# A change to a kernel

A Trainium2 kernel in raw Bass. Each change is traced through the code before it is run; then its result is given, and at the end why.

## The inputs

From the reference program:

~~~python
D_MODEL = 1024
BATCH = 1
SEQ = 1024
DEPTH = 1
HEAD_DIM = 64
GDN_HEADS = 6
GDN_DIM = GDN_HEADS * HEAD_DIM
GDN_CONV = 4
GDN_CHUNK = 64
NSA_HEADS = 6
NSA_KV_HEADS = 2
NSA_GROUP = NSA_HEADS // NSA_KV_HEADS
NSA_DIM = NSA_HEADS * HEAD_DIM
NSA_KV_DIM = NSA_KV_HEADS * HEAD_DIM
CMP_STRIDE = 16
CMP_LEN = 2 * CMP_STRIDE
SEL_BLOCK = 64
SEL_TOPK = 8
WINDOW = 512
Q_BLOCK = 128
CONV_CH = 256
CONV_WIDTH = 31
MIX_DIM = GDN_DIM + NSA_DIM + CONV_CH
D_FF = 2816
FFN_CONV = 3
ROPE_THETA = 10000.0
EPS = 1e-6
NEG = -1e30
FORCE = 1e4
SPLIT_SIZES = (GDN_DIM, GDN_DIM, GDN_DIM, GDN_DIM, GDN_HEADS, GDN_HEADS,
               NSA_DIM, NSA_KV_DIM, NSA_KV_DIM, NSA_KV_DIM, NSA_KV_DIM, NSA_KV_DIM, NSA_KV_DIM,
               3 * NSA_HEADS, 2 * CONV_CH)
IN_DIM = sum(SPLIT_SIZES)
kernel_name = "hybrid_gdn_nsa_conformer_block"
_drawn_inputs = setup_inputs
def setup_inputs(seed: int = 0) -> dict:
    key = jax.random.key(seed)
    ks = jax.random.split(key, 26)
    f32 = jnp.float32
    nrm = lambda k, shape, sc: jax.random.normal(k, shape, f32) * sc
    gain = lambda k, n: 1.0 + 0.05 * jax.random.normal(k, (DEPTH, n), f32)
    dt = jnp.exp(jax.random.uniform(ks[10], (DEPTH, GDN_HEADS), f32, math.log(1e-3), math.log(1e-1)))
    return {
        "x": jax.random.normal(ks[0], (BATCH, SEQ, D_MODEL), f32),
        "positions": (jnp.arange(SEQ, dtype=jnp.int32)[None, :]
                      + jax.random.randint(ks[1], (BATCH, 1), 0, SEQ, dtype=jnp.int32)),
        "norm_mix_pre": gain(ks[2], D_MODEL),
        "norm_mix_post": gain(ks[3], D_MODEL),
        "norm_ffn_pre": gain(ks[4], D_MODEL),
        "norm_ffn_post": gain(ks[5], D_MODEL),
        "w_in": nrm(ks[6], (DEPTH, D_MODEL, IN_DIM), D_MODEL ** -0.5),
        "w_out": nrm(ks[7], (DEPTH, MIX_DIM, D_MODEL), MIX_DIM ** -0.5),
        "gdn_conv_w": nrm(ks[8], (DEPTH, GDN_CONV, 3 * GDN_DIM), GDN_CONV ** -0.5),
        "gdn_a_log": jnp.log(jax.random.uniform(ks[9], (DEPTH, GDN_HEADS), f32, 1.0, 16.0)),
        "gdn_dt_bias": dt + jnp.log(-jnp.expm1(-dt)),
        "gdn_norm_g": gain(ks[11], HEAD_DIM),
        "nsa_cmp_wk": nrm(ks[12], (DEPTH, CMP_LEN, HEAD_DIM, HEAD_DIM), (CMP_LEN * HEAD_DIM) ** -0.5),
        "nsa_cmp_wv": nrm(ks[13], (DEPTH, CMP_LEN, HEAD_DIM, HEAD_DIM), (CMP_LEN * HEAD_DIM) ** -0.5),
        "nsa_cmp_pe_k": nrm(ks[14], (DEPTH, CMP_LEN, HEAD_DIM), 0.02),
        "nsa_cmp_pe_v": nrm(ks[15], (DEPTH, CMP_LEN, HEAD_DIM), 0.02),
        "cc_dw_w": nrm(ks[16], (DEPTH, CONV_WIDTH, CONV_CH), CONV_WIDTH ** -0.5),
        "cc_dw_b": nrm(ks[17], (DEPTH, CONV_CH), 0.02),
        "cc_ln_g": gain(ks[18], CONV_CH),
        "cc_ln_b": nrm(ks[19], (DEPTH, CONV_CH), 0.02),
        "ffn_w_up": nrm(ks[20], (DEPTH, D_MODEL, 2 * D_FF), D_MODEL ** -0.5),
        "ffn_conv_w": nrm(ks[21], (DEPTH, FFN_CONV, 2 * D_FF), FFN_CONV ** -0.5),
        "ffn_w_down": nrm(ks[22], (DEPTH, D_FF, D_MODEL), D_FF ** -0.5),
    }
def setup_inputs(seed=0):
    import zlib
    import numpy as np
    out = dict(_drawn_inputs(seed))
    spreads = {}
    factors = {'nsa_cmp_pe_k': 22.322, 'nsa_cmp_pe_v': 4.584, 'cc_dw_b': 3.027, 'cc_ln_b': 5.28}
    for name, (base, spread) in spreads.items():
        noise = np.random.default_rng([zlib.crc32(name.encode()), seed]).standard_normal(out[name].shape)
        drawn = base * np.exp(spread * noise) if base else spread * noise
        out[name] = __import__('jax').numpy.asarray(drawn.astype(out[name].dtype))
    for name, factor in factors.items():
        out[name] = (out[name] * factor).astype(out[name].dtype)
    return out
~~~

## The kernel

This version passes the check below. Parts that the changes do not touch are left out, as marked.

~~~python
import math
from contextlib import ExitStack
import numpy as np
import concourse.bass as bass
from concourse import mybir
F32 = mybir.dt.float32
BF16 = mybir.dt.bfloat16
I32 = mybir.dt.int32
F32R = mybir.dt.float32r
ACT = mybir.ActivationFunctionType
ALU = mybir.AluOpType
AX = mybir.AxisListType
P = 128
S = 1024
D = 1024
NT = S // P
KD = D // P
HD = 64
GH = 6
GDIM = GH * HD
CH = 64
NH = 6
# ... lines 23 to 33 left out
DFF = 2816
NF = DFF // P
EPS = 1e-6
# ... lines 37 to 51 left out
PIECE_USE = [1 + PIECE_SEM[:n].count(c) for n, c in enumerate(PIECE_SEM)]
# ... lines 53 to 59 left out
class Regions:
    def __init__(self, arena):
        self.arena = arena
    def view(self, at, shape, dtype=F32):
# ... lines 64 to 67 left out
        if len(shape) > 1:
            names = " ".join(f"d{i}" for i in range(len(shape)))
            v = v.rearrange(f"p ({names}) -> p {names}", **{f"d{i}": n for i, n in enumerate(shape)})
# ... lines 71 to 78 left out
        self.sem, self.n = sem, 0
# ... lines 80 to 85 left out
SPLIT_W = 1.0 / 64
def inv_freq():
    return (1.0 / (np.float32(THETA) ** (np.arange(0, HD, 2, dtype=np.float32) / np.float32(HD)))).astype(np.float32)
PC_GMIX, PC_GFFN, PC_GCONV, PC_CCW, PC_CCB, PC_LNG, PC_LNB, PC_GNG = 0, 8, 16, 52, 114, 116, 118, 120
PC_FCONV, PC_PEK, PC_PEV = 128, 128 + 3 * 2 * NF, 128 + 3 * 2 * NF + CLEN
# ... lines 91 to 124 left out
def ring(sizes, ends):
    at, places, after = 0, [], []
    for i, (n, r) in enumerate(sizes):
# ... lines 128 to 132 left out
        old = [k for k, p in enumerate(places) if p < at + n and at < p + sizes[k][0]]
        places.append(at)
        after.append(old[-1] if old else None)
        at += n
    return places, after
WO_EARLY = 5
THREADS = {
    "i": [("I0",), ("I1",), ("I2",), ("I3",), ("I4",)],
    "g": sum(map(gdn_prepare, range(NT)), []),
    "c": sum(map(gdn_scan, range(NT)), []),
    "s": nsa_scores(),
    "r": sum(map(nsa_ranks, range(NT)), []),
    "t": sum(nsa_blocks("NT"), []),
    "v": sum((x + [("Nu",) + group] for x, group in zip(nsa_blocks("NV"), GROUPS)), []),
    "o": sum(([("Nc2", t), ("Nb", t, 1), ("Nc3", t), ("Nb", t, 0), ("No", t)] for t in range(NT)), []),
    "w": [("WO", c) for c in range(KD)],
    "m": [("WM", t) for t in range(3)],
    "p": [("WP", k) for k in range(WO_EARLY)],
}
ORDER = (
    "gsgggiisggiiisgsssgsssssgtsssgvsvssssggtssssggstssgvsrsgvsgosoogstssvggvvsvsgsstsstsggsosssvvvgstsgt"
    "sosssvvvgrosssgogcssoggsccscttggsssscvvgsttssvgcsgscssgvsvttggcvvtggoscssgsvvttsggvvvssossgttssggssv"
    "rvtsgosooggvvgstssgccvvttssgvtsscggvvvttgsssgcvvtsggcotsgsvsvttsggrvvvcgcsogsgtctsssggvvgttccvggosgo"
    "occggvvcctgsstssggcsgsgrrsrrrsvgvttsvggcsrvtvtsggcvcvcrsggrttvcgsvvtrtggsssocggvctssgcsvccvvsttgsgos"
    "gcvvsstggsstsgvostggssscsgvvvsggosgosgsrrtrtgsggcgvvgrttcsggsgvvrrrttggcvcggssrcgvvssttggvvrgssttggc"
    "cvgssvggvosgttccsggccvvttsscgvvttgvovstsgvtgcovvgggccsttggcsvvvgsoggstsoggssctsgsggssgvvrrggrttssgvr"
    "vttccggvrrvvttsgccvvttgsrgccvvttsgsvvrtgvstocsgrvtgsgcvsggsvtctsggsvvgttsvggsosgcsvvtostggsvvttsggvv"
    "scgostggsscsosgrrvvcsttggvvrrsttgrsvvrttscggvvrstvtgccssgcvvcrsrgcttsggvvttggcsvtvvsggocvssgtstggccg"
    "vvsggttggvvgvotcssvggttcgvcvttsoggvmsvgtvstooggscvcccvgttsgsvvtctgvtsvtswcvtvvtcwvtvtvctvtcvwvttcvwv"
    "vccocwcccwcmpppmwwopp"
)
_next = {name: iter(steps) for name, steps in THREADS.items()}
MIX = [next(_next[name]) for name in ORDER]
assert not any(list(left) for left in _next.values())
HT = NT // 2
LATE = {
    "n_cv": ("prow_zeroed", 1),
    "n_ou": ("pos_zeroed", 1),
    "qkv_st": ("prow_in", 224),
    "qk_in0": ("pos_in", 64),
    "kc_hi": ("rope_arg", 2),
    "kc_lo": ("pool_own", 4),
    "qk_in1": ("w_gate", 128),
    "wo_mm": ("cm_done", 18),
    "v_tp": ("h_tp", 8),
    "up_mm": ("tm_done", 16),
    "dn_mm": ("kT_done", 8),
    "dn_t": ("cc_tp", 8),
    "wo_hi": ("w_hi", 28),
    "w_sq": ("ssq", 16),
    "w_ln": ("rms", 8),
    "w_rs": ("tap0", 9),
    "v_sq": ("qkv_ready", 9),
    "v_ln": ("z_out", 3),
    "v_rs": ("kT_out", 8),
    "v_hi": ("h_hi", 8),
    "up_hi": ("w_hi", 36),
# ... lines 190 to 195 stand in the diff
    "ap_hi": ("rope_tab", 2),
    "ap_lo": ("rot", 40),
    "w_y": ("h_scaled", 8),
    "v_hn": ("v_hn", 0),
    "wo_lv": ("conv_done", 9),
    "wo_used": ("b_dm", 16),
    "up_c1": ("rot_mul", 16),
    "up_conv": ("up_conv", 0),
    "f_y": ("cc_ag", 8),
    "wo_lo": ("w_lo", 28),
    "x1": ("h_lo", 8),
    "v_lo": ("rot", 32),
    "up_lo": ("w_lo", 33),
    "up_prod": ("ident_ready", 2),
    "dn_lo": ("w_lo", 77),
    "fin": ("h_lo", 16),
    "wo_st0": ("w_st0", 160),
    "wo_st1": ("w_st1", 112),
    "xr_in0": ("x_in0", 32),
    "xr_in1": ("x_in1", 32),
    "xr_in2": ("gmix_in", 16),
    "up_st0": ("x_in2", 32),
    "up_st1": ("x_in3", 32),
    "up_st2": ("w_gate", 192),
    "dn_st0": ("w_st0", 224),
    "dn_st1": ("w_st1", 176),
    "dn_st2": ("w_st2", 112),
    "dn_st3": ("w_st3", 64),
    "x1r0": ("x_in0", 80),
    "x1r1": ("x_in1", 80),
    "x1r2": ("gpost_in", 32),
    "x1r3": ("gp_in", 32),
}
def build(nc, a, out, scratch, qkv_mid):
    ctx = ExitStack()
    with ctx:
        sem_names = {}
        def sem(name):
            if name not in sem_names:
                sem_names[name] = ctx.enter_context(nc.semaphore(name))
            return sem_names[name]
        def late(name, value=0):
            early, base = LATE[name]
            return sem(early), base + value
        arena_at = -(-nc.sbuf_base // 32) * 32
        arena = ctx.enter_context(nc.sbuf_tensor("arena", [P, 53200], F32))
        R = Regions(arena)
        def shaped(t, shape):
            names = " ".join(f"d{i}" for i in range(len(shape)))
            return t[:, :].rearrange(f"p ({names}) -> p {names}", **{f"d{i}": n for i, n in enumerate(shape)})
        def rounded(name, at, shape):
            return shaped(nc.alloc_sbuf_tensor_at(name, [P, math.prod(shape)], F32R, offset=arena_at + 4 * at), shape)
        def plain(name, at, shape):
            return shaped(nc.alloc_sbuf_tensor_at(name, [P, math.prod(shape)], F32, offset=arena_at + 4 * at), shape)
        psum = ctx.enter_context(nc.psum_tensor("psum", [P, 8, 512], F32))
# ... lines 251 to 318 left out
        eps_w = small([1])
        stat_a = small([NT * GH])
        stat_b = small([NT * GH])
        assert at[0] <= 53200 - 2 * HT * P
# ... lines 323 to 325 left out
        ssq = small([NT])
# ... lines 327 to 338 left out
        ident_r, causal_r, far_r = [rounded(name, 39008 + P * n, [P]) for n, name in enumerate(("ident_r", "causal_r", "far_r"))]
# ... lines 340 to 386 left out
        mix_p = [rounded(f"mix_p{c}", w, [KD, P]) for c, w in enumerate(mixp_at)]
# ... lines 388 to 397 left out
        Xc, Tc = Drhs, qg
        Sbd = mix1([3, P])
        p_area = m1[0]
        p_size = 16384 - m1[0]
        p_at, p_after = ring([((key_blocks(t, kind)[1] - key_blocks(t, kind)[0]) * P, t >= 4) for t, kind, _ in GROUPS
                              for _ in range(GRP)], (p_size, p_size + 5 * 768))
        m1[0] = 24576
        vn = mix1([GH, HD])
        on = mix1([GH, HD])
        sq2 = mix1([GH, HD])
        vcbd = mix1([3, P])
        ptc = mix1([3, P])
        assert m1[0] <= 26624
        ck_cos, ck_sin, ck = [vn.rearrange("p h d -> p (h d)")[:, P * c:P * c + HD] for c in range(3)]
        cv = on.rearrange("p h d -> p (h d)")[:, 0:HD]
        ck_rows = [slice(CH * kv, CH * kv + NCMP) for kv in range(KV)]
        kct = rounded("kct", 24576 + 2 * GDIM, [2, HD])
        kctf = plain("kctf", 24576 + 2 * GDIM, [2 * HD])
        kdec = [mix2([GH, HD]) for _ in range(2)]
        nwq = [mix2([3, 4, CH])]
        assert m2[0] <= 44128
        def mix2r(name, shape):
            mix2(shape)
            return rounded(name, m2[0] - math.prod(shape), shape)
        m2[0] = 27776
        qstk = [mix2r(f"qstk{kv}", [GRP, P]) for kv in range(KV)]
        assert m2[0] <= 28672
        m2[0] = 20480
        pt = [mix2([GRP, P]) for _ in range(2)]
        mix2([2 * GDIM])
        ot = mix2([GRP, P])
        assert m2[0] <= 22528
        m2[0] = 22528
        uu = [mix2([GH, HD]) for _ in range(2)]
        nwq.append(mix2([3, 4, CH]))
        QTc = [mix2([GH, CH])]
        assert m2[0] <= 24576
        m2[0] = 46176
        QTc.append(mix2([GH, CH]))
        csc = mix2([NH, CH])
        oacc = mix2([NH, HD])
        otmp = mix2([NH, HD])
        cmpg = mix2([NSLC, NSLC])
        cmpe = mix2([NSLC, NSLC])
        assert m2[0] <= 48224
        wo_at = [8192, 10240, 26624, 14336, 16384, 18432, 12288, 24576]
        wo_p = [rounded(f"wo_p{c}", w, [D]) for c, w in enumerate(wo_at)]
        wo_q = [rounded(f"wo_q{c}", w + 1024, [D]) for c, w in enumerate(wo_at)]
        wo_st = [R.view(w, [D]) for w in (48224, 49248)]
        x1 = [R.view(20480 + 1024 * c, [D]) for c in range(2)]
        xr = [R.view(w, [D]) for w in (22528, 23552, 28672)]
        hn2 = xr
        gpost_mix = R.view(32768, [D])
        gffn = R.view(33792, [D])
# ... lines 452 to 457 stand in the diff
        up_slot = lambda u: 3 + u if u < 2 else u % 3
        up_st = [R.view(w, [KD, P]) for w in up_at]
        up_p = [rounded(f"up_p{c}", w + 1024, [KD, P]) for c, w in enumerate(up_at)]
        up_q = [rounded(f"up_q{c}", w + 2048, [KD, P]) for c, w in enumerate(up_at)]
        y_up = [R.view(18432 + 1024 * c, [S]) for c in range(2)]
        dn_slot = (2, 0, 1, 3)
        dn_st = [R.view(slot_at[c], [D]) for c in dn_slot]
        dn_p = [rounded(f"dn_p{c}", slot_at[c] + 1024, [D]) for c in dn_slot]
        dn_q = [rounded(f"dn_q{c}", slot_at[c] + 2048, [D]) for c in dn_slot]
        ap_at = (52176, 27648, 37888, 38912)
        ap_p = [rounded(f"ap_p{c}", w, [HT * P]) for c, w in enumerate(ap_at)]
        ap_q = [rounded(f"ap_q{c}", w + HT * P, [HT * P]) for c, w in enumerate(ap_at)]
        gpost_ffn = R.view(40960, [D])
        y_dn = R.view(43008, [NT, D])
        x1r = lambda t: y_dn[:, (t + HT) % NT]
        junk2 = R.view(39936, [D])
        dn_ps = [psum[:, 2 * c:2 * c + 2, :].rearrange("p a b -> p (a b)") for c in range(HT)]
        tq_ps = lambda t: (psum[:, 6:8, :] if t < NT - 1 else psum[:, 1:4:2, :]).rearrange("p a (k c) -> p a k c", c=P)
        h2_of = lambda h, t: h[:, :, t * P:(t + 1) * P].rearrange("p (a k) c -> p a k c", a=2)
        wm_ps = [psum[:, 2 * c:2 * c + 2, :].rearrange("p a b -> p (a b)") for c in range(3)]
        up_ps = [psum[:, 4 * c:4 * c + 4, :].rearrange("p (g a) b -> p g (a b)", g=2) for c in range(2)]
        cm_ps = [psum[:, 2 * s:2 * s + 2, :].rearrange("p a b -> p (a b)") for s in range(2)]
        x_ps = [psum[:, 4 + 2 * s:6 + 2 * s, :].rearrange("p a b -> p (a b)") for s in range(2)]
        glu = x_ps
        conf_ps = psum[:, 4:8, :].rearrange("p a b -> p (a b)")
        block = ctx.enter_context(nc.Block())
        x_d, w_in = a["x"], a["w_in"]
        def conf_transposes(pe):
            pe.wait_ge(sem("cc_conv"), 1)
            for t in range(NT):
                for c in range(2):
                    ins = pe.transpose(conf_ps[:, t * CCH + c * P:t * CCH + (c + 1) * P], cacc[:, c, t * P:(t + 1) * P], ident)
                ins.then_inc(sem("cc_tp"), 1)
        def conf_stats(v):
            for t in range(NT):
                v.wait_ge(sem("cc_tp"), (t | 1) + 1)
                v.bn_stats(lnst[:, t], conf_ps[:, t * CCH:(t + 1) * CCH]).then_inc(sem("cc_st"), 1)
            for t in range(NT):
                v.wait_ge(sem("cc_st"), t + 1)
                v.bn_aggr(lnag[:, t], lnst[:, t]).then_inc(sem("cc_ag"), 1)
        def conf_normal(v):
            v.wait_ge(sem("cc_rs"), 1)
            v.wait_ge(sem("cc_tp"), NT)
            for t in range(NT):
                v.tensor_scalar(ctok[:, t], conf_ps[:, t * CCH:(t + 1) * CCH], lnag[:, t, 0:1], lnr[:, t:t + 1], ALU.subtract, ALU.mult)\
                    .then_inc(sem("cc_nrm"), 1)
        def conf_back(pe):
            pe.wait_ge(sem("cc_nrm"), NT)
            for t in range(NT):
                for c in range(2):
                    ins = pe.transpose(x_ps[c][:, t * P:(t + 1) * P], ctok[:, t, c * P:(c + 1) * P], ident)
            ins.then_inc(sem("cc_bk"), 1)
        def conf_spread(act):
            act.wait_ge(sem("cc_ag"), NT)
            act.activation(lnr, lnag[:, :, 1], ACT.Ln, bias=eps_c).then_inc(sem("cc_rt"), 1)
            act.wait_ge(sem("cc_rt"), 1)
            act.activation(lnr, lnr, ACT.Exp, scale=-0.5).then_inc(sem("cc_rs"), 1)
        def conf_act(act):
            act.wait_ge(sem("cc_bk"), 1)
            act.wait_ge(sem("cm_done"), NU_CM)
            for c in range(2):
                act.activation(cact[:, c], x_ps[c], ACT.Silu, scale=pcol[:, PC_LNG + c:PC_LNG + c + 1],
                               bias=pcol[:, PC_LNB + c:PC_LNB + c + 1]).then_inc(sem("cc_act"), 1)
# ... lines 521 to 532 left out
        def probs(u):
            t, kind, _ = GROUPS[u // GRP]
            k0, k1 = key_blocks(t, kind)
            return R.view(p_area + p_at[u], [(k1 - k0) * P])
# ... lines 537 to 539 left out
        for t, kind, _ in GROUPS:
            k0, k1 = key_blocks(t, kind)
            s_banks += [(4, 5) if k1 - k0 > 4 else (4 + (len(s_banks) + g) % 2,) for g in range(GRP)]
# ... lines 543 to 546 left out
        LO, HI = slice(0, CH), slice(CH, P)
# ... lines 548 to 574 left out
        def mixer_constants(pool, own, part):
# ... lines 576 to 599 left out
            elif part == CONST_PARTS - 1:
# ... lines 601 to 606 left out
                for i in range(4):
                    for half, rows in enumerate((LO, HI)):
# ... lines 609 to 716 left out
        def mixer_act(act):
            flat = lambda x: x.rearrange("p h d -> p (h d)")
            def I0():
# ... lines 720 to 722 left out
                for c in range(2):
                    for par, rows in enumerate((LO, HI)):
                        src = psum[rows, 2, 128 + 64 * c:176 + 64 * c].rearrange("p (t h e) -> p t h e", t=NT, e=2)[:, :, :, par]
                        act.activation(EGL[rows, :, c, :], src, ACT.Exp).then_inc(sem("gp_exp"), 1)
            def I2():
                act.wait_ge(sem("kc_rot"), 2)
                act.activation(kct[:, 0], ck, ACT.Copy, scale=SPLIT_W)\
# ... lines 730 to 733 left out
            def I4():
                act.wait_ge(sem("vc_mm"), 1)
                act.wait_ge(sem("kc_zero"), 2)
                for kv, rows in enumerate(ck_rows):
# ... lines 738 to 741 left out
            def A1a(t):
                act.wait_ge(sem("g_qk"), t + 1)
                for i in range(2):
                    act.activation(flat(sq)[:, GDIM * i:GDIM * i + GDIM], psum[:, i, 0:GDIM], ACT.Square).then_inc(sem("g_sq"), 1)
            def A1s(t):
                act.wait_ge(sem("g_ss"), t + 1)
                act.activation(rs, ss, ACT.Ln, bias=eps_c).then_inc(sem("g_ln"), 1)
                act.wait_ge(sem("g_ln"), t + 1)
                act.activation(rs, rs, ACT.Exp, scale=-0.5).then_inc(sem("g_rs"), 1)
# ... lines 751 to 762 left out
            def A4(t):
# ... lines 764 to 766 left out
                act.activation(nwq[t % 2][:, :, 0:4:3], psum[:, 1, 0:GDIM].rearrange("p (h c d) -> p h c d", h=3, c=2), ACT.Copy, scale=-1.0).then_inc(sem("g_uw"), 1)
            def C1(t, c):
# ... lines 769 to 774 left out
                act.activation(flat(sq2)[rows], psum[rows, 2, 0:GDIM], ACT.Square).then_inc(sem("c_sq"), 1)
            def C1s(t):
                act.wait_ge(sem("c_ss"), t + 1)
                act.activation(rs2, ss2, ACT.Ln, bias=eps_c, scale=1.0 / HD).then_inc(sem("c_ln"), 1)
                act.wait_ge(sem("c_ln"), t + 1)
                act.activation(rs2, rs2, ACT.Exp, scale=-0.5).then_inc(sem("c_rs"), 1)
# ... lines 781 to 793 left out
            def Nx(t, kind, h):
                k0, k1 = key_blocks(t, kind)
                u = s_use(t, kind, h)
                n = (k1 - k0) * P
# ... lines 798 to 801 left out
                act.activation(probs(u), s_psum(u, n), ACT.Exp,
                               bias=nmx[:, u % 2:u % 2 + 1], accum_out=psums[:, NH * kind + h:NH * kind + h + 1]).then_inc(sem("n_exp"), 1)
# ... lines 804 to 814 left out
            def No(t):
                act.wait_ge(sem("n_ptm"), pt_use(("No", t)) + 1)
                tok = slice(t * P, (t + 1) * P)
                act.activation(mix[:, 3:6, tok], psum[:, 6, 0:GDIM].rearrange("p (h c) -> p h c", h=3), ACT.Copy).then_inc(sem("n_pt"), 1)
            def WO(c):
# ... lines 820 to 829 left out
                act.activation(wo_p[c], wo_st[c % 2], ACT.Copy, scale=1.0 - SPLIT_W).then_inc(late("wo_hi")[0], 1)
# ... lines 831 to 838 left out
        def mixer_dve(v):
# ... lines 840 to 853 left out
            def I2():
                v.wait_ge(*late("kc_hi", 1))
                v.scalar_tensor_tensor(out=kct[:, 1], in0=kct[:, 0], scalar=1.0 - 1.0 / SPLIT_W, in1=ck, op0=ALU.mult, op1=ALU.add)\
# ... lines 857 to 919 left out
            def C2(t):
# ... lines 921 to 923 left out
                for c in range(2):
                    tok = slice(t * P + c * CH, t * P + (c + 1) * CH)
# ... lines 926 to 971 left out
            def Ns(t, kind, h):
                k0, k1 = key_blocks(t, kind)
                u = s_use(t, kind, h)
                n = (k1 - k0) * P
# ... lines 976 to 998 left out
        def mixer_pe(pe):
            def I0():
# ... lines 1001 to 1003 left out
                for i, m in enumerate((Ucum, SL, half_ones[0], half_ones[1])):
# ... lines 1005 to 1188 left out
            def Ns(t, kind, h):
                k0, k1 = key_blocks(t, kind)
# ... lines 1191 to 1198 left out
                for c0 in range(k0, k1, 4):
                    c1 = min(c0 + 4, k1)
                    bank = s_banks[u][(c0 - k0) // 4]
                    o = psum[:, bank, 0:(c1 - c0) * P]
                    last = c1 == k1
                    sel = kind == 0 and t >= 4
                    far_c = kind == 1 and t >= WINDOW // P and c0 == k0
# ... lines 1206 to 1212 left out
                    if last:
                        ins = pe.matmul(o[:, (c1 - c0 - 1) * P:], ident_r, causal_r, start=False, stop=True, skip_group_check=True)
                ins.then_inc(sem("n_sm"), 1)
            def NT_(t, kind, kv, b):
# ... lines 1217 to 1225 left out
                k0, _ = key_blocks(t, kind)
                for g in range(GRP):
                    ins = pe.transpose(psum[:, bank, g * P:(g + 1) * P], probs(u + g)[:, (b - k0) * P:(b - k0 + 1) * P], ident)
                ins.then_inc(turned, 1)
            def NV(t, kind, kv, b):
# ... lines 1231 to 1234 left out
                k0, k1 = key_blocks(t, kind)
                if b == k0:
# ... lines 1237 to 1240 left out
                for tok in (LO, HI):
                    ins = pe.matmul(psum[tok, 7, 0:GDIM // 2], val[:, b, kind, HD * kv:HD * (kv + 1)], pt[x % 2][:, :, tok],
                                    start=b == k0, stop=True, skip_group_check=True)
# ... lines 1244 to 1263 left out
        def mix_split_hi(act, t):
# ... lines 1265 to 1269 left out
            act.activation(mix_p[mixp_of(t)], mix[:, :, t * P:(t + 1) * P], ACT.Copy, scale=SPLIT_W).then_inc(sem("mx_hi"), 1)
        def mix_split_lo(v, t):
            v.wait_ge(sem("mx_hi"), t + 1)
            tok = slice(t * P, (t + 1) * P)
            v.scalar_tensor_tensor(out=mix_q[:, :, tok], in0=mix_p[mixp_of(t)], scalar=1.0 - 1.0 / SPLIT_W, in1=mix[:, :, tok],
                                   op0=ALU.mult, op1=ALU.add).then_inc(sem("mx_lo"), 1)
        def wout_product(pe, t, ks, first, last):
            pe.wait_ge(sem("mx_lo"), t + 1)
            if t >= 3 and first:
                pe.wait_ge(*late("w_y", max(x for x in range(t) if WM_SLOT[x] == WM_SLOT[t]) + 1))
            for k in ks:
                if t < 2:
                    wo_ready(pe, k)
                for x, w in ((mix_p[mixp_of(t)], wo_p[k]), (mix_q[:, :, t * P:(t + 1) * P], wo_q[k])):
                    for n in range(2):
                        ins = pe.matmul(wm_ps[WM_SLOT[t]][:, n * 512:(n + 1) * 512], x[:, k], w[:, n * 512:(n + 1) * 512],
                                        start=first and k == ks[0] and w is wo_p[k], stop=True, skip_group_check=True)
            if last:
# ... lines 1288 to 1320 left out
        def wout_act(act):
            def W1(t):
                act.wait_ge(*late("wo_mm", t + 1))
                act.activation(mix_p[mixp_of(t)].rearrange("p k c -> p (k c)"), wm_ps[WM_SLOT[t]], ACT.Square,
                               accum_out=wss[:, t:t + 1]).then_inc(late("w_sq")[0], 1)
                act.wait_ge(*late("w_sq", t + 1))
                act.activation(wrs[:, t:t + 1], wss[:, t:t + 1], ACT.Ln, bias=eps_w, scale=1.0 / D).then_inc(late("w_ln")[0], 1)
                act.wait_ge(*late("w_ln", t + 1))
                act.activation(wrs[:, t:t + 1], wrs[:, t:t + 1], ACT.Exp, scale=-0.5).then_inc(late("w_rs")[0], 1)
            def WN(t):
                act.wait_ge(*late("x1", t + 1))
                act.activation(hn2[t % 3], x1[t % 2], ACT.Square, accum_out=wss[:, NT + t:NT + t + 1]).then_inc(late("v_sq")[0], 1)
                act.wait_ge(*late("v_sq", t + 1))
                act.activation(wrs[:, NT + t:NT + t + 1], wss[:, NT + t:NT + t + 1], ACT.Ln, bias=eps_c, scale=1.0 / D).then_inc(late("v_ln")[0], 1)
                act.wait_ge(*late("v_ln", t + 1))
                act.activation(wrs[:, NT + t:NT + t + 1], wrs[:, NT + t:NT + t + 1], ACT.Exp, scale=-0.5).then_inc(late("v_rs")[0], 1)
            def H(t):
                act.wait_ge(*late("v_tp", t + 1))
                act.activation(h2_of(h2_p, t), tq_ps(t), ACT.Copy, scale=SPLIT_W)\
# ... lines 1340 to 1343 left out
        def wout_dve(v):
            def W1(t):
# ... lines 1346 to 1351 left out
                v.scalar_tensor_tensor(out=x1[t % 2], in0=wm_ps[WM_SLOT[t]], scalar=wrs[:, t:t + 1], in1=gpost_mix,
# ... lines 1353 to 1356 left out
            def WN(t):
                v.wait_ge(*late("v_rs", t + 1))
                v.scalar_tensor_tensor(out=hn2[t % 3], in0=x1[t % 2], scalar=wrs[:, NT + t:NT + t + 1], in1=gffn,
                                       op0=ALU.mult, op1=ALU.mult).then_inc(late("v_hn")[0], 1)
            def H(t):
                v.wait_ge(*late("v_hi", t + 1))
                v.scalar_tensor_tensor(out=h2_of(h2_q, t), in0=h2_of(h2_p, t), scalar=1.0 - 1.0 / SPLIT_W,
                                       in1=tq_ps(t), op0=ALU.mult, op1=ALU.add).then_inc(late("v_lo")[0], 1)
            wrun(dict(P=W1, N=WN, H=H, S=lambda t: mix_split_lo(v, t)))
        def up_products(pe, u, halves, ks=range(KD)):
            j, g = divmod(u, 2)
            for k in ks:
                for w, x in ((up_p[up_slot(u)], h2_p), (up_q[up_slot(u)], h2_q)):
                    for h in halves:
# ... lines 1371 to 1373 left out
        def wout_pe(pe):
            def turn(t):
# ... lines 1376 to 1378 left out
                for k in range(KD):
                    ins = pe.transpose(tq_ps(t)[:, k // HT, k % HT], hn2[t % 3][:, k * P:(k + 1) * P], ident)
                ins.then_inc(late("v_tp")[0], 1)
            def up_begin(u, ks=range(KD)):
                if ks[0] == 0:
                    if u == 0:
                        pe.wait_ge(*late("v_lo", HT))
# ... lines 1386 to 1396 left out
            for n, k in enumerate(W_LAST):
# ... lines 1398 to 1408 left out
            up_begin(2, range(HT))
            turn(NT - 1)
            up_begin(2, range(HT, KD))
        NU = 2 * NF
# ... lines 1413 to 1420 left out
        def up_split_hi(act, u):
# ... lines 1422 to 1424 left out
            act.activation(up_p[up_slot(u)], up_st[up_slot(u)], ACT.Copy, scale=1.0 - SPLIT_W).then_inc(late("up_hi")[0], 1)
# ... lines 1426 to 1428 left out
        def tap(n, u):
            j, g = divmod(u, 2)
            col = PC_FCONV + (2 * n + g) * NF + j
# ... lines 1432 to 1435 left out
        def up_act(act):
            for s in range(2):
                act.wait_ge(sem(f"x1_st{s}"), 16 * NT // 2)
            for u in range(NU):
# ... lines 1440 to 1443 left out
                act.activation(up_y(u), up_ps[j % 2][:, g], ACT.Copy, scale=tap(2, u)).then_inc(late("up_tap")[0], 1)
# ... lines 1445 to 1487 left out
        DN = 2 * NF
        def dn_used(act, kk):
            m, k = divmod(kk, NF)
            if k == NF - 1:
                act.wait_ge(*late("dn_t", HT * m + HT))
            else:
                act.wait_ge(*late("dn_mm", (NF - 1) * m + k + 1))
        def dn_split_hi(act, kk):
# ... lines 1496 to 1499 left out
                act.wait_ge(*late("up_mm", min(NU - 2 + kk, NU)))
            act.activation(dn_p[kk % 4], dn_st[kk % 4], ACT.Copy, scale=1.0 - SPLIT_W).then_inc(late("dn_hi")[0], 1)
        def dn_split_lo(eng, kk):
            eng.wait_ge(*late("dn_hi", kk + 1))
            eng.tensor_tensor(dn_q[kk % 4], dn_st[kk % 4], dn_p[kk % 4], ALU.subtract).then_inc(late("dn_lo")[0] if kk < 3 else sem("dn_lv"), 1)
        def dn_ready(eng, kk):
            eng.wait_ge(*late("dn_lo", kk + 1)) if kk < 3 else eng.wait_ge(sem("dn_lv"), kk - 2)
        def act_rows(kk):
            m, k = divmod(kk, NF)
            return act_f[k][:, HT * P * m:HT * P * (m + 1)]
        def act_split_hi(act, kk):
            act.wait_ge(*late("up_prod", min(kk, NF - 1) + 1))
            if kk >= 4:
                dn_used(act, kk - 4)
            elif kk >= 2:
                act.wait_ge(*late("up_mm", NU))
            act.activation(ap_p[kk % 4], act_rows(kk), ACT.Copy, scale=SPLIT_W).then_inc(late("ap_hi")[0], 1)
        def act_split_lo(v, kk):
            v.wait_ge(*late("ap_hi", kk + 1))
            v.scalar_tensor_tensor(out=ap_q[kk % 4], in0=ap_p[kk % 4], scalar=1.0 - 1.0 / SPLIT_W, in1=act_rows(kk),
                                   op0=ALU.mult, op1=ALU.add).then_inc(late("ap_lo")[0], 1)
        def down_load(sp, kk):
            k = kk % NF
            sp.dma_start(dn_st[kk % 4], a["ffn_w_down"][0, k * P:(k + 1) * P, :]).then_inc(late(f"dn_st{kk % 4}")[0], 16)
        def down_loads(sp):
            for kk in range(3):
                sp.wait_ge(*late("up_lo", NU - 2 + kk))
                down_load(sp, kk)
            for s in range(2):
                sp.wait_ge(sem(f"x1_st{s}"), 16 * NT // 2)
            sp.wait_ge(*late("up_mm", NU))
            def x1_loads(m):
                for t in range(HT):
                    sp.dma_start(x1r(HT * m + t), scratch[(HT * m + t) * P:(HT * m + t + 1) * P, :]).then_inc(late(f"x1r{t}")[0], 16)
            def stores(m):
                for t in range(HT * m, HT * m + HT):
                    for c in range(2 if t == NT - 1 else 1):
                        sp.wait_ge(sem("fin_v"), t + 1 + c)
                        cols = slice(c * D // 2, (c + 1) * D // 2) if t == NT - 1 else slice(0, D)
                        sp.dma_start(out[0, t * P:(t + 1) * P, cols], y_dn[:, t, cols]).then_inc(sem("stored"), 16)
            for kk in range(3, DN):
                if kk >= 4:
                    dn_ready(sp, kk - 4)
                down_load(sp, kk)
                if kk == 8:
                    sp.dma_start(gpost_ffn, a["norm_ffn_post"][0].partition_broadcast(P)).then_inc(sem("gpost2_in"), 16)
                    x1_loads(0)
                if kk == NF + 11:
                    stores(0)
                if kk == NF + 15:
                    sp.wait_ge(sem("stored"), 16 * HT)
                    x1_loads(1)
            stores(1)
            sp.wait_ge(sem("stored"), 16 * (NT + 1))
        def down_act(act):
# ... lines 1555 to 1563 stand in the diff
                if kk == NF + 2:
                    for t in range(HT):
                        norm(t)
                dn_split_hi(act, kk)
                act_split_hi(act, kk)
            for t in range(HT, NT):
                norm(t)
        def down_dve(v):
# ... lines 1572 to 1589 stand in the diff
                    add(t)
            def add(t):
                v.wait_ge(*late("f_y", t + 1))
                v.wait_ge(*late(f"x1r{t % HT}", 16 * (t // HT + 1)))
                v.tensor_tensor(y_dn[:, t], y_dn[:, t], x1r(t), ALU.add).then_inc(sem("fin_v"), 1)
            for kk in range(2, DN):
                if kk == NF + 2:
                    for t in range(HT):
                        finish(t)
                if kk > 2:
                    dn_split_lo(v, kk)
                act_split_lo(v, kk)
                if NF + 4 <= kk < NF + 4 + HT:
                    add(kk - NF - 4)
# ... lines 1604 to 1614 stand in the diff
                    ins.then_inc(late("dn_t")[0], 1)
                return ins
            def ready(kk):
                dn_ready(pe, kk)
                pe.wait_ge(*late("ap_lo", kk + 1))
            for m in range(2):
                k0 = NF * m
                tiles = range(HT * m, HT * m + HT)
                for part in (tiles[:HT - 1], tiles[HT - 1:]):
                    for k in range(2):
                        ready(k0 + k)
                        for t in part:
                            if k == 0 and m:
                                pe.wait_ge(*late("f_y", t - HT + 1))
                            elif k == 0:
                                pe.wait_ge(*late("up_conv", NU - HT + 1 + t))
                            ins = pair(k0 + k, t, k == 0, False)
                        if part[-1] == tiles[-1]:
                            ins.then_inc(late("dn_mm")[0], 1)
                own_k = 4 if m else 2
                for k in range(2, NF - own_k):
                    ready(k0 + k)
                    for t in tiles:
# ... lines 1638 to 1649 stand in the diff
            if 3 <= n < 22:
                sp.wait_ge(sem("w_lo"), n - 2)
            elif n == 23:
                sp.wait_ge(sem("w_lo"), 23)
            elif n == 24:
                sp.wait_ge(sem("w_lo"), 24)
            elif n == 25:
                sp.wait_ge(sem("kT_done"), NT)
            elif n == 26:
                sp.wait_ge(sem("tm_done"), 2 * NT)
            elif n == 27:
                sp.wait_ge(sem("w_lo"), 25)
            rows = w_in[0].rearrange("(k p) n -> p k n", p=P)
            if kind == "q":
                rows = rows[:, 2 * c:2 * c + 2]
                if n > 20:
                    sp.wait_ge(sem("w_hi"), n)
                sp.dma_start(st[:, :, NH * HD:NH * HD + 2 * GH], rows[:, :, C_GA:C_GA + 2 * GH]).then_inc(sem("w_gate"), 16)
                sp.dma_start(st[:, :, NH * HD + 2 * GH:], rows[:, :, C_NG:C_NG + 3 * NH]).then_inc(sem("w_gate"), 16)
                rows = rows[:, :, C_NQ:C_NQ + NH * HD]
                st = st[:, :, 0:NH * HD]
            elif kind == "kv":
                rows = rows[:, 2 * c:2 * c + 2, C_NKS:C_NKS + 4 * P]
            elif kind == "cm":
                rows = rows[:, :, CM_COLS[c]:CM_COLS[c] + P]
            else:
                col = C_NKC if kind == "kc" else C_NVC
                rows = rows[:, 4 * c:4 * c + 4, col:col + P]
            sp.dma_start(st, rows).then_inc(sem(f"w_st{PIECE_SEM[n]}"), 16)
        def split_hi(act, n):
            kind, c = PIECES[n]
            act.wait_ge(sem(f"w_st{PIECE_SEM[n]}"), 16 * PIECE_USE[n])
            if kind == "cm" and c >= 3:
                act.wait_ge(sem("cm_done"), c - 2)
            elif kind == "q":
                act.wait_ge(sem("w_gate"), 32 * (1 + [k for k, _ in PIECES[:n]].count("q")))
                act.wait_ge(*late("qkv_st", 16 * 9))
                if c < 2:
                    act.wait_ge(sem("w_lo"), 22)
            elif kind == "kv":
                act.wait_ge(sem("rope_tab"), 2)
                act.wait_ge(sem("h_tp"), NT)
            elif kind == "kc":
                act.wait_ge(sem("kT_done"), NT)
            elif kind == "vc":
                act.wait_ge(sem("tm_done"), 2 * NT)
            st, (p, _) = piece(n)
            act.activation(p, st, ACT.Copy, scale=1.0 - SPLIT_W).then_inc(sem("w_hi"), 1)
        def split_lo(pool, n):
            st, (p, q) = piece(n)
            pool.wait_ge(sem("w_hi"), n + 1)
            pool.tensor_tensor(q, st, p, ALU.subtract).then_inc(sem("w_lo"), 1)
        def h_hi(act, t):
            act.wait_ge(sem("h_tp"), t + 1)
            act.activation(h_p[:, :, t * P:(t + 1) * P], x_ps[t % 2].rearrange("p (k c) -> p k c", k=KD), ACT.Copy, scale=SPLIT_W)\
                .then_inc(sem("h_hi"), 1)
        def h_lo(v, t):
            v.wait_ge(sem("h_hi"), t + 1)
            tok = slice(t * P, (t + 1) * P)
            v.scalar_tensor_tensor(out=h_q[:, :, tok], in0=h_p[:, :, tok], scalar=1.0 - 1.0 / SPLIT_W,
# ... lines 1710 to 1718 left out
        def k_hi(act, t):
# ... lines 1720 to 1722 left out
            act.activation(ks[t % 2][:, :, 0], kr[t % 2].rearrange("p w (k d) -> p (w k) d", k=KV), ACT.Copy, scale=SPLIT_W)\
                .then_inc(sem("k_hi"), 1)
        def k_lo(v, t):
            v.wait_ge(sem("k_hi"), t + 1)
            v.scalar_tensor_tensor(out=ks[t % 2][:, :, 1], in0=ks[t % 2][:, :, 0], scalar=1.0 - 1.0 / SPLIT_W,
                                   in1=kr[t % 2].rearrange("p w (k d) -> p (w k) d", k=KV), op0=ALU.mult, op1=ALU.add)\
                .then_inc(sem("k_lo"), 1)
        def q_hi(act, t):
            act.wait_ge(sem("rot"), 2 * NT + 2 * t + 2)
            act.activation(qs[t][:, :, 0], qtmp[t % 2], ACT.Copy, scale=1.0 - SPLIT_W).then_inc(sem("q_hi"), 1)
# ... lines 1733 to 1756 left out
        def _(sp):
# ... lines 1758 to 1773 left out
            for half in range(2):
                c = slice(HD * half, HD * half + HD)
# ... lines 1776 to 1800 left out
        def _(pool):
# ... lines 1802 to 1805 left out
            own.up(pool.memset(eps_c, EPS))
            own.up(pool.memset(eps_w, EPS * SPLIT_W * SPLIT_W))
# ... lines 1808 to 1855 left out
        def _(act):
# ... lines 1857 to 1859 left out
            for t in range(NT):
                act.wait_ge(sem(f"x_in{t % 4}"), 16 * (t // 4 + 1))
                act.activation(xsq, x_in[t % 4], ACT.Square, accum_out=ssq[:, t:t + 1]).then_inc(sem("ssq"), 1)
                act.wait_ge(sem("ssq"), 2 * t + 1)
                act.activation(rms[:, t:t + 1], ssq[:, t:t + 1], ACT.Ln, bias=eps_c, scale=1.0 / D).then_inc(sem("ssq"), 1)
                act.wait_ge(sem("ssq"), 2 * t + 2)
                act.activation(rstd[:, t:t + 1], rms[:, t:t + 1], ACT.Exp, scale=-0.5).then_inc(sem("rms"), 1)
# ... lines 1867 to 1876 left out
            for i in range(U_KC):
                ps = cm_ps[i % 2]
                act.wait_ge(sem("cm_done"), i + 1)
                if i < U_CONV:
                    if i % 2 == 0:
                        act.activation(cacc[:, i // 2], ps, ACT.Copy, scale=1.0 / SPLIT_W).then_inc(sem("cu_out"), 1)
                    else:
                        act.activation(glu[i // 2], ps, ACT.Tanh, scale=0.5 / SPLIT_W).then_inc(sem("cu_out"), 1)
                elif i < U_Z:
# ... lines 1886 to 1889 left out
                    act.activation(y_qkv[c % 3], ps, ACT.Copy,
                                   scale=pcol[:, PC_GCONV + 27 + c:PC_GCONV + 28 + c]).then_inc(sem("tap0"), 1)
                else:
                    act.activation(zT[:, i - U_Z], ps, ACT.Silu, scale=1.0 / SPLIT_W).then_inc(sem("z_out"), 1)
# ... lines 1894 to 1899 left out
            for t in range(NT):
                act.wait_ge(sem("tm_done"), t + 1)
                act.activation(val[:, t], tm_bank("KV", t).rearrange("p (w c) -> p w c", w=4)[:, 1:4:2, :], ACT.Copy,
                               scale=1.0 / SPLIT_W).then_inc(sem("tm_act"), 1)
# ... lines 1904 to 1909 left out
            for t in range(NT):
                act.wait_ge(sem("tm_done"), NT + t + 1)
                ps = tm_bank("Q", t)
                act.activation(ab[:, t], ps[:, NH * HD:NH * HD + 2 * GH], ACT.Copy, scale=1.0 / SPLIT_W).then_inc(sem("ab_out"), 1)
                act.activation(gate[:, t], ps[:, NH * HD + 2 * GH:QCOLS], ACT.Copy, scale=1.0 / SPLIT_W).then_inc(sem("tm_act"), 1)
# ... lines 1915 to 1926 left out
            act.activation(stat_a, stat_b, ACT.Exp, scale=-1.0).then_inc(sem("gp_e"), 1)
            act.wait_ge(sem("gp_e"), 1)
            act.activation(stat_a, stat_a, ACT.Ln, bias=ones_c).then_inc(sem("gp_e"), 1)
            act.activation(alog, alog, ACT.Exp).then_inc(sem("gp_e"), 1)
            act.activation(stat_c, ab[:, :, GH:], ACT.Exp, scale=-1.0).then_inc(sem("gp_e"), 1)
            act.activation(gate, gate, ACT.Exp, scale=-1.0).then_inc(sem("gp_e"), 1)
# ... lines 1933 to 1942 left out
        def _(v):
# ... lines 1944 to 1967 left out
            for t in range(NT):
# ... lines 1969 to 1977 left out
                if t == NT // 2:
# ... lines 1979 to 1983 left out
                    for c0, n in ((PC_FCONV, 6 * NF), (PC_GCONV, 36)):
                        own.up(v.tensor_scalar(pcol[:, c0:c0 + n], pcol[:, c0:c0 + n], 1.0 / SPLIT_W, None, ALU.mult))
# ... lines 1986 to 2004 left out
            for i in range(U_KC):
# ... lines 2006 to 2022 left out
                if i == 2:
                    v.wait_ge(sem("rope_tab"), 2)
                    for tab in (cos_t, sin_t):
                        own.up(v.tensor_scalar(tab[:, 0:NT], tab[:, 0:NT], 1.0 / SPLIT_W, None, ALU.mult))
# ... lines 2027 to 2029 left out
            for n in range(2 * NT):
# ... lines 2031 to 2038 left out
                for tab, dst in ((cos_t, (kmc, tmc)[b]), (sin_t, (kms, tms)[b])):
# ... lines 2040 to 2043 left out
                    else:
                        ins = v.scalar_tensor_tensor(out=dst[s].rearrange("p (c d) -> p c d", d=32),
                                                     in0=ps[:, 0:384].rearrange("p (c d) -> p c d", d=32),
                                                     scalar=HD ** -0.5 / SPLIT_W, in1=bc(tab[:, t], 1, 12), op0=ALU.mult, op1=ALU.mult)
# ... lines 2048 to 2060 left out
            v.scalar_tensor_tensor(out=stat_b, in0=beta, scalar=-1.0, in1=beta, op0=ALU.mult, op1=ALU.max).then_inc(sem("gp_abs"), 1)
# ... lines 2062 to 2075 left out
            for j, (dst, pe0) in enumerate(((kcat, PC_PEK), (vcat, PC_PEV))):
                v.wait_ge(sem("cm_done"), U_KC + j + 1)
                for half in range(2):
                    pe_ = pcol[:, pe0 + STRIDE * half:pe0 + STRIDE * half + STRIDE]
                    v.scalar_tensor_tensor(out=dst[:, half].rearrange("p (l n) -> p l n", l=STRIDE),
                                           in0=cm_ps[j].rearrange("p (n l) -> p l n", l=STRIDE), scalar=1.0 / SPLIT_W,
# ... lines 2082 to 2087 left out
        def _(pe):
# ... lines 2089 to 2128 left out
            for n, (name, t) in enumerate(TM_STEPS):
# ... lines 2130 to 2135 left out
                tok = slice(t * P, (t + 1) * P)
                for k in range(KD):
                    if t == 0 and k % 2 == 0:
                        pe.wait_ge(sem("w_lo"), 1 + max(PIECES.index((name.lower(), c)) for c in range(k // 2 + 1)))
                    for side, x in enumerate((h_p, h_q)):
# ... lines 2141 to 2154 left out
def kernel(**inputs):
# ... lines 2156 to 2166 left out
    out = nc.dram_tensor("out_0", (1, S, D), F32, kind="ExternalOutput").ap()
    scratch = nc.dram_tensor("x_mid", (S, D), F32, kind="Internal").ap()
# ... lines 2169 to 2172 left out
~~~

## The check

Each version is built for the chip and then run in the instruction-level simulator with its race detector on. The run must end, and the outputs must be finite and agree with the reference within bounds. A version can fail by a data race, a semaphore race, a deadlock, NaN or inf, wrong values, a read of memory that it has not written, or a refusal by the build. The simulator fills memory that was never written with NaN and refuses most reads of bytes that still belong to an earlier tile. The race detector takes semaphore waits and drains, with what follows from them, as order. Queue order serves between TensorE's matmuls and transposes, except in the row-tile case below; on another engine it does not order a compute instruction's write after an earlier compute instruction's read, whatever the distance. It also counts as data races, when nothing orders them, two engines on one PSUM bank and 32-partition quadrant, reads included; two matmuls from different row tiles of one tiling mode into one bank and quadrant; and two Pool instructions in which different Q7 cores both read or both write the same 16 partitions, the cores being counted from each operand's start partition. A wait on an engine's compute instruction covers its earlier compute instructions. Most reads of SBUF or PSUM bytes last written under another tensor's name are refused, padding included.

## Change 1, to the kernel above

~~~diff
--- before.py
+++ after.py
@@ -190,6 +190,7 @@
     "up_tap": ("tm_act", 16),
     "up_silu": ("cu_out", 4),
     "f_sq": ("ssq", 24),
+    "f_b": ("cc_rt", 1),
     "f_ln": ("rms", 16),
     "f_rs": ("tap0", 17),
     "dn_hi": ("w_hi", 80),
@@ -452,6 +453,7 @@
         h2_p = rounded("h2_p", 34816, [KD, S])
         h2_q = rounded("h2_q", 43008, [KD, S])
         wss, wrs = stat_a[:, 0:2 * NT], stat_b[:, 0:2 * NT]
+        half_ss = stat_b[:, 2 * NT:2 * NT + 1]
         act_f = [R.view(w, [S]) for w in [*range(0, 15360, S), *range(20480, 28672, S)]][:NF]
         slot_at = (28672, 31744, 15360, 34816)
         up_at = (*slot_at[:3], 8192, 12288)
@@ -1555,9 +1557,19 @@
             act.preload_act_table_set("natural_log_exp_and_others")
             def norm(t):
                 act.wait_ge(*late("dn_t", t + 1))
-                act.activation(junk2, dn_ps[t % HT], ACT.Square, accum_out=wss[:, t:t + 1]).then_inc(late("f_sq")[0], 1)
-                act.wait_ge(*late("f_sq", t + 1))
-                act.activation(wrs[:, t:t + 1], wss[:, t:t + 1], ACT.Ln, bias=eps_w, scale=1.0 / D).then_inc(late("f_ln")[0], 1)
+                if t == NT - 1:
+                    for c in range(2):
+                        cols = slice(c * D // 2, (c + 1) * D // 2)
+                        act.wait_ge(*late("dn_t", t + 1 + c))
+                        act.activation(junk2[:, cols], dn_ps[t % HT][:, cols], ACT.Square, accum_out=wss[:, t + c:t + c + 1])\
+                            .then_inc(late("f_sq")[0], 1)
+                    act.wait_ge(*late("f_sq", t + 2))
+                    act.wait_ge(*late("f_b", 1))
+                    act.activation(wrs[:, t:t + 1], wss[:, t + 1:t + 2], ACT.Ln, bias=half_ss, scale=1.0 / D).then_inc(late("f_ln")[0], 1)
+                else:
+                    act.activation(junk2, dn_ps[t % HT], ACT.Square, accum_out=wss[:, t:t + 1]).then_inc(late("f_sq")[0], 1)
+                    act.wait_ge(*late("f_sq", t + 1))
+                    act.activation(wrs[:, t:t + 1], wss[:, t:t + 1], ACT.Ln, bias=eps_w, scale=1.0 / D).then_inc(late("f_ln")[0], 1)
                 act.wait_ge(*late("f_ln", t + 1))
                 act.activation(wrs[:, t:t + 1], wrs[:, t:t + 1], ACT.Exp, scale=-0.5).then_inc(late("f_rs")[0], 1)
             for kk in range(3, DN):
@@ -1572,18 +1584,25 @@
             def finish(t):
                 if t == 0:
                     v.wait_ge(sem("gpost2_in"), 16)
-                v.wait_ge(*late("f_rs", t + 1))
                 if t >= HT:
                     v.wait_ge(sem("fin_v"), t - HT + 1)
                 if t == NT - 1:
+                    halves = [slice(c * D // 2, (c + 1) * D // 2) for c in range(2)]
+                    for c, cols in enumerate(halves):
+                        v.wait_ge(*late("dn_t", t + 1 + c))
+                        v.tensor_tensor(y_dn[:, t, cols], dn_ps[t % HT][:, cols], gpost_ffn[:, cols], ALU.mult).then_inc(late("f_y")[0], 1)
+                        if c == 0:
+                            v.wait_ge(*late("f_sq", t + 1))
+                            v.tensor_scalar(half_ss, wss[:, t:t + 1], 1.0 / D, EPS * SPLIT_W * SPLIT_W, ALU.mult, ALU.add)\
+                                .then_inc(late("f_b")[0], 1)
+                    v.wait_ge(*late("f_rs", t + 1))
                     v.wait_ge(*late(f"x1r{t % HT}", 16 * (t // HT + 1)))
-                    for c in range(2):
-                        cols = slice(c * D // 2, (c + 1) * D // 2)
-                        v.scalar_tensor_tensor(out=y_dn[:, t, cols], in0=dn_ps[t % HT][:, cols], scalar=wrs[:, t:t + 1], in1=gpost_ffn[:, cols],
-                                               op0=ALU.mult, op1=ALU.mult).then_inc(late("f_y")[0], 1)
+                    for c, cols in enumerate(halves):
                         v.wait_ge(*late("f_y", t + 1 + c))
-                        v.tensor_tensor(y_dn[:, t, cols], y_dn[:, t, cols], x1r(t)[:, cols], ALU.add).then_inc(sem("fin_v"), 1)
+                        v.scalar_tensor_tensor(out=y_dn[:, t, cols], in0=y_dn[:, t, cols], scalar=wrs[:, t:t + 1], in1=x1r(t)[:, cols],
+                                               op0=ALU.mult, op1=ALU.add).then_inc(sem("fin_v"), 1)
                     return
+                v.wait_ge(*late("f_rs", t + 1))
                 v.scalar_tensor_tensor(out=y_dn[:, t], in0=dn_ps[t % HT], scalar=wrs[:, t:t + 1], in1=gpost_ffn,
                                        op0=ALU.mult, op1=ALU.mult).then_inc(late("f_y")[0], 1)
                 if t >= HT:
@@ -1604,11 +1623,11 @@
             for t in range(HT, NT):
                 finish(t)
         def down_pe(pe):
-            def pair(kk, t, first, last):
+            def pair(kk, t, first, last, cols=(0, 1)):
                 s = kk % 4
                 tok = slice((t % HT) * P, (t % HT + 1) * P)
                 for x, w in ((ap_p[s], dn_p[s]), (ap_q[s], dn_q[s])):
-                    for n in range(2):
+                    for n in cols:
                         ins = pe.matmul(dn_ps[t % HT][:, n * 512:(n + 1) * 512], x[:, tok], w[:, n * 512:(n + 1) * 512],
                                         start=first and x is ap_p[s], stop=True, skip_group_check=True)
                 if last:
@@ -1638,12 +1657,14 @@
                         ins = pair(k0 + k, t, False, False)
                     ins.then_inc(late("dn_mm")[0], 1)
                 for t in tiles:
-                    for k in range(NF - own_k, NF):
-                        if t == tiles[0]:
-                            ready(k0 + k)
-                        ins = pair(k0 + k, t, False, k == NF - 1)
-                        if t == tiles[-1] and k < NF - 1:
-                            ins.then_inc(late("dn_mm")[0], 1)
+                    last = t == NT - 1
+                    for cols in ((0,), (1,)) if last else ((0, 1),):
+                        for k in range(NF - own_k, NF):
+                            if t == tiles[0]:
+                                ready(k0 + k)
+                            ins = pair(k0 + k, t, False, k == NF - 1, cols)
+                            if t == tiles[-1] and k < NF - 1 and not last:
+                                ins.then_inc(late("dn_mm")[0], 1)
         def piece_load(sp, n):
             kind, c = PIECES[n]
             st, _ = piece(n)
~~~

### Trace

1. Hunks in order.
- LATE: new name `f_b` on semaphore `cc_rt`, base 1.
- Views: `half_ss` is `stat_b` column 16, shape [128,1], SBUF.
- `down_act.norm`: tile 7 is squared in two halves out of `dn_ps[3]` (PSUM banks 6 and 7) into `junk2`, sums into `wss` columns 7 and 8. The Ln takes `bias=half_ss` after a wait on `f_b`.
- `down_dve.finish`: the `f_rs` wait moves down. Tile 7 multiplies each PSUM half by `gpost_ffn` after a wait on `dn_t`, writes `half_ss`, then scales and adds `x1r`.
- `pair`: new argument `cols`.
- `down_pe` tail: for tile 7 the last four k steps run bank 6 first, then bank 7. The `dn_mm` increments of that tail are dropped.

2. Does `f_b` count correctly? `cc_rt` is incremented once in `conf_spread` (`.then_inc(sem("cc_rt"), 1)`) and ACT waits `cc_rt >= 1` there. The base 1 agrees. The new DVE increment takes it to 2, and `late("f_b", 1)` waits for 2. The DVE increment follows `f_sq`, an ACT increment issued long after ACT's early wait. Only one increment can meet the value 2.

3. Who writes `half_ss` before its read? `stat_b = small([NT * GH])` has 48 columns, so column 16 is in bounds and outside `wrs` (columns 0 to 15). DVE writes it with `v.tensor_scalar(half_ss, wss[:, t:t + 1], ...)`, and ACT reads it after `f_b`. It is a slice of `stat_b`, hence the same name. The earlier reader `act.activation(stat_a, stat_b, ACT.Exp, ...)` is an earlier ACT instruction, covered by the DVE's wait on `f_sq`.

4. `dn_t` counts. `pair(..., last)` increments once per call with `k == NF - 1` (NF = 22).
- m = 0: tiles 0 to 3 give 1 to 4.
- m = 1: tiles 4, 5, 6 give 5, 6, 7.
- Tile 7, `cols=(0,)`, k = 18 to 21: value 8, bank 6 complete.
- Tile 7, `cols=(1,)`: value 9, bank 7 complete.

ACT and DVE both wait `t + 1 + c` = 8 and 9, which are reached. While PE still writes bank 7, the readers at value 8 touch bank 6 only. `dn_used` with `k == NF - 1` is reached only for kk - 4 = 21, waiting 4, as before. PE against the readers is closed by `wait_ge(*late("dn_t", t + 1 + c))`.

5. Dropped `dn_mm` increments: does any wait starve? For m = 0, `last` is false on every tile, so the count reaches 2 + 18 + 1 = 21. For m = 1, `own_k` = 4: two increments from k = 0, 1 and sixteen from k = 2 to 17 give 39. The three for k = 18 to 20 are gone. The largest printed wait is `dn_used(act, kk - 4)` at kk = 43: 39 gives m = 1, k = 17, value 21 + 17 + 1 = 39, which is met exactly. Part of `dn_split_hi` is left out, so its waits are not judged. The printed waits all complete.

6. Accumulation in PSUM. `start=first and x is ap_p[s]` is still set at k = 0 with `cols=(0, 1)`, once per bank. The tail only adds, in a different order between the two banks. Each bank still receives 22 × 2 products. `ready` is waited at `tiles[0]`, tile 4, which is ahead of tile 7 on PE.

7. The arithmetic for tile 7. `half_ss` = ss0/D + EPS·SPLIT_W², and the Ln computes ln(ss1/D + half_ss), equal to the old ln(ss/D + eps_w). The output (psum·gpost)·rs + x1 equals the old (psum·rs·gpost) + x1. `wss` column 8 was last read by `wout_act.WN` on ACT, followed by completed waits on `v_ln`. `f_sq` runs 1 to 7, then 8 and 9, and the wait `t + 2` = 9 matches. The operands are legal: one PSUM input per DVE instruction, an SBUF pointer for the bias.

8. SBUF hazards for tile 7 on DVE. `y_dn[:, 7]` is also `x1r(3)`, read by `add(3)`, whose increment is `fin_v` 4. The kept wait `fin_v >= t - HT + 1` = 4 orders the overwrite. `f_y` reaches 8 and 9 on the two products, and each final instruction waits for its own half. `x1r3 >= 32` stands before the reads of `x1r(7)`. `fin_v` reaches 8 and 9, as `stores` expects with `t + 1 + c`. Tiles 0 to 6 keep `f_rs` ahead of their PSUM read.

9. The wait that moved: what orders ACT and DVE on banks 6 and 7? In the old code the DVE read of `dn_ps[3]` stood behind `f_rs >= 8`, which follows the ACT Square over both banks. In the new code the two streams for c = 0 are:
- ACT: `act.wait_ge(*late("dn_t", t + 1 + c))` at 8, then `act.activation(junk2[:, cols], dn_ps[t % HT][:, cols], ACT.Square, ...)`, reading bank 6 on all 128 partitions.
- DVE: `v.wait_ge(*late("dn_t", t + 1 + c))` at 8, then `v.tensor_tensor(y_dn[:, t, cols], dn_ps[t % HT][:, cols], gpost_ffn[:, cols], ALU.mult)`, reading the same bank 6 on all 128 partitions.

10. Does an earlier wait put one behind the other? Before its first product the DVE has waited on `f_rs` 7 (tile 6), `fin_v` 4 and `dn_t` 8. `f_rs` 7 comes from an ACT instruction issued before the tile 7 Square, so it does not cover that Square. The wait `late("f_sq", t + 1)` = 8 stands after the product, in front of `half_ss` only. ACT, for its part, has no wait on `f_y`, and its wait on `f_b` comes after both Squares. Nothing orders the two reads of bank 6.

11. Bank 7, c = 1. The DVE has by then waited `f_sq` 8, which covers the first Square only. The second Square increments `f_sq` to 9, and no DVE wait names 9 before the product. ACT waits `f_b` after issuing that Square. This pair is unordered as well. The Trainium skill, "PSUM — Partial Sum Buffer", states that two different engines on one bank and quadrant collide, a ScalarE read with a VectorE read included, and that colliding readers mostly get wrong data. The check counts such a pair as a data race.

12. Weighing. Counts, operands, initial writes and arithmetic close in steps 2 to 8, so a build refusal, a hang and a semaphore race are not expected from the printed lines. The missing order in steps 9 to 11 holds on every schedule, since no semaphore links the two reads. The version is forecast to fail first with a data race on PSUM bank 6 between the ACT Square and the DVE `tensor_tensor` of tile 7, with bank 7 to follow.

Verdict before the run: it fails with a data race (chance of passing: 3 in 100).

### Result

The version failed with a data race.

~~~text
PsumBankConflict: PSUM bank conflict (core 0): DVE READ(psum) and the earlier Activation READ(psum) both use PSUM bank 6, partitions 0-31, and nothing orders them: the earlier instruction is Activation instruction #924 and engine DVE is only synchronized with Activation instructions through #923.
Prior Instruction I-3371 : ACT Activation wait:S[cc_tp]>=16 out=[dt.float32@arena_set+39936:[[53200, 128], [1, 512]], dt.float32@arena_set+51817:[[53200, 128], [1, 1]]] in=[dt.float32@psum_set+3072:[[4096, 128], [1, 512]], 0, 1, 0] func=ActivationFunctionType.Square  update:S[ssq]++1
Current Instruction I-5479 : DVE TensorTensor wait:S[cc_tp]>=16 out=[dt.float32@arena_set+50176:[[53200, 128], [1, 512]]] in=[dt.float32@psum_set+3072:[[4096, 128], [1, 512]], dt.float32@arena_set+40960:[[53200, 128], [1, 512]]] op=AluOpType.mult  update:S[cc_ag]++1
~~~

## Trying a fix

Steps 9 to 11 found this fault. Activation #924 is the c = 0 Square; DVE's knowledge ends at #923, likely tile 6's Exp behind `f_rs` 7. Both name `cc_tp` 16, `dn_t` 8. Each product needs its own half's Square: `f_sq` 8, then 9, which also covers bank 7.

~~~diff
--- before.py
+++ after.py
@@ -1590,5 +1590,5 @@
                     halves = [slice(c * D // 2, (c + 1) * D // 2) for c in range(2)]
                     for c, cols in enumerate(halves):
-                        v.wait_ge(*late("dn_t", t + 1 + c))
+                        v.wait_ge(*late("f_sq", t + 1 + c))
                         v.tensor_tensor(y_dn[:, t, cols], dn_ps[t % HT][:, cols], gpost_ffn[:, cols], ALU.mult).then_inc(late("f_y")[0], 1)
                         if c == 0:
~~~

Each product now follows the Square of its half, and that Square follows `dn_t` 8 or 9, so PE stays covered. Squares on bank 7 may still overlap the product on bank 6. No cycle arises: both Squares precede ACT's wait on `f_b`. The later `f_sq` 8 wait becomes redundant but harmless. `half_ss` arithmetic and the split tail have not yet run to the end; left-out lines could still hold a fault. Chance of passing: 93 in 100.

The patched version passed the check.

The run confirms that the simulator finds no fault once each product waits for the Square of its half; the patched version was not run on a chip. The patch cures the fault. It gives up the overlap of product and Square within one half, and keeps the split tail and the product ahead of the normalisation. Bank 7 was not tested alone, so that pair rests on the code and the whole run.

## Why change 1 failed

The rule is in the Trainium skill, "PSUM — Partial Sum Buffer": two engines must not use one bank and quadrant unordered, reads included. One shared `dn_t` increment releases both readers, and a common start is no order between them.

Before the change, `late("f_rs", t + 1)` stood ahead of the DVE read and gave the order, since it follows the whole Square.

A chip would likely meet this fault too (not run): for such a pair that page reports a collision error and wrong read data.

The trace in hindsight. Steps 9 to 11 decided it: they named the pair, its banks and the missing wait. The bank 7 race of step 11 was not reported, since the failing run stopped at bank 6.

Step 5 holds on recount. For m = 0, `own_k` = 2, so k = 0, 1 give 2, `range(2, 20)` gives 18 and k = 20 gives 1, in all 21. For m = 1 the first k steps give 21 + 2 + 16 = 39.

That step left the unprinted waits of `dn_split_hi` open. The patched version keeps the same PE tail and ran to its end, so the dropped `dn_mm` increments starve nothing in the simulator.

To carry over. When a wait is moved below a PSUM access, check for each bank and quadrant that every access by another engine is still ordered against it, by a wait or a chain of waits, because read against read also collides.
